# A change to a kernel

A Trainium2 kernel in raw Bass. Each change is traced through the code before it is run; then its result is given, and at the end why.

## The inputs

From the reference program:

~~~python
D_MODEL = 1024
BATCH = 1
SEQ = 512
DEPTH = 1
CHUNK = 64
Q_BLOCK = 128
FOX_HEADS = D_MODEL // 128
FOX_HD = 64
FOX_W = FOX_HEADS * FOX_HD
ML_HEADS = 4
ML_HD = D_MODEL // 8
ML_W = ML_HEADS * ML_HD
CONV_K = 4
N_MEM = 256
X_HEADS = 4
X_HD = D_MODEL // X_HEADS
D_FF = 4 * D_MODEL
N_BRANCH = 2
EPS = 1e-6
SPLIT_SIZES = (FOX_W, FOX_W, FOX_W, FOX_HEADS,
               2 * ML_W, ML_W, ML_W, ML_HEADS, ML_HEADS,
               N_BRANCH * D_MODEL)
IN_WIDTH = sum(SPLIT_SIZES)
SPLIT_POINTS = tuple(int(s) for s in np.cumsum(SPLIT_SIZES)[:-1])
kernel_name = "hybrid_fox_mlstm_gated_trunk"
_drawn_inputs = setup_inputs
def setup_inputs(seed: int = 0) -> dict:
    key = jax.random.key(seed)
    ks = jax.random.split(key, 32)
    f32 = jnp.float32
    def nrm(k, shape, fan_in):
        return jax.random.normal(k, shape, f32) * (fan_in ** -0.5)
    def gain(k, shape):
        return 1.0 + 0.02 * jax.random.normal(k, shape, f32)
    return {
        "x": jax.random.normal(ks[0], (BATCH, SEQ, D_MODEL), f32),
        "mem": jax.random.normal(ks[1], (BATCH, N_MEM, D_MODEL), f32),
        "norm_mix": gain(ks[2], (DEPTH, D_MODEL)),
        "norm_xattn": gain(ks[3], (DEPTH, D_MODEL)),
        "norm_mem": gain(ks[4], (DEPTH, D_MODEL)),
        "norm_mlp": gain(ks[5], (DEPTH, D_MODEL)),
        "w_in": nrm(ks[6], (DEPTH, D_MODEL, IN_WIDTH), D_MODEL),
        "b_fox_f": jax.random.uniform(ks[7], (DEPTH, FOX_HEADS), f32, 2.0, 5.0),
        "b_mlstm_i": 0.1 * jax.random.normal(ks[8], (DEPTH, ML_HEADS), f32),
        "b_mlstm_f": jax.random.uniform(ks[9], (DEPTH, ML_HEADS), f32, 3.0, 6.0),
        "b_gate": 0.01 * jax.random.normal(ks[10], (DEPTH, N_BRANCH * D_MODEL), f32),
        "conv_w": nrm(ks[11], (DEPTH, CONV_K, 2 * ML_W), CONV_K),
        "conv_b": 0.01 * jax.random.normal(ks[12], (DEPTH, 2 * ML_W), f32),
        "mlstm_norm": gain(ks[13], (DEPTH, ML_W)),
        "w_up_fox": nrm(ks[14], (DEPTH, FOX_W, D_MODEL), FOX_W),
        "w_up_mlstm": nrm(ks[15], (DEPTH, ML_W, D_MODEL), ML_W),
        "w_mix_out": nrm(ks[16], (DEPTH, D_MODEL, D_MODEL), D_MODEL),
        "w_xq": nrm(ks[17], (DEPTH, D_MODEL, D_MODEL), D_MODEL),
        "w_xkv": nrm(ks[18], (DEPTH, D_MODEL, 2 * D_MODEL), D_MODEL),
        "w_xo": nrm(ks[19], (DEPTH, D_MODEL, D_MODEL), D_MODEL),
        "w_mlp_in": nrm(ks[20], (DEPTH, D_MODEL, D_FF), D_MODEL),
        "w_mlp_out": nrm(ks[21], (DEPTH, D_FF, D_MODEL), D_FF),
        "norm_final": gain(ks[22], (D_MODEL,)),
    }
def setup_inputs(seed=0):
    import zlib
    import numpy as np
    out = dict(_drawn_inputs(seed))
    spreads = {}
    factors = {'norm_mix': 4.647,
     'norm_xattn': 8.0,
     'norm_mem': 8.0,
     'norm_mlp': 9.179,
     'b_mlstm_i': 64.0,
     'b_gate': 8.0,
     'conv_b': 24.327,
     'mlstm_norm': 8.0,
     'norm_final': 22.46}
    for name, (base, spread) in spreads.items():
        noise = np.random.default_rng([zlib.crc32(name.encode()), seed]).standard_normal(out[name].shape)
        drawn = base * np.exp(spread * noise) if base else spread * noise
        out[name] = __import__('jax').numpy.asarray(drawn.astype(out[name].dtype))
    for name, factor in factors.items():
        out[name] = (out[name] * factor).astype(out[name].dtype)
    return out
~~~

## The kernel

This version passes the check below. Parts that the changes do not touch are left out, as marked.

~~~python
from contextlib import ExitStack
import concourse.bass as bass
from concourse import mybir
F32 = mybir.dt.float32
F32R = mybir.dt.float32r
BF16 = mybir.dt.bfloat16
I32 = mybir.dt.int32
ALU = mybir.AluOpType
ACT = mybir.ActivationFunctionType
AX_X = mybir.AxisListType.X
P = 128
TOK = 512
NT = TOK // P
DM = 1024
KT = DM // P
FF = 4 * DM
MEM = 256
FOX_HEADS, FOX_HD = 8, 64
ML_HEADS, ML_HD = 4, 128
X_HEADS, X_HD = 4, 256
HALF_W = 512
CONV_K = 4
EPS = 1e-6
SEED = float(0x5F3759DF - 2 ** 30 - 2 ** 22)
HIDE = -1e30
C_FQ, C_FK, C_FV, C_FF = 0, 512, 1024, 1536
C_MQ, C_MK, C_MV, C_MO, C_MI, C_GF, C_GM = 1544, 2056, 2568, 3080, 3592, 3600, 4624
RING = 12
EDGE = 256
LOT = 4
STAGES = 3
WARM_UP = (6, 9)
LAST = FF // DM - 1
PRODUCTS = 7
PRODUCT = ((0, 0), (1, 0), (2, 0), (4, 2), (3, 1), (5, 3), (6, 0))
SUMMED = {1: (1, 0), 4: (2, 1), 2: (2, 0), 6: (3, 0)}
PAIRS = FOX_HEADS // 2
N_FOX = PAIRS * NT
N_ML = ML_HEADS * NT
N_X = X_HEADS * NT
X0 = N_ML
KB = 1024
ALIGN = 512
def make_units():
    u = [
        ("fox_v", "w_in", 0, KT, C_FV, NT),
        ("fox_q", "w_in", 0, KT, C_FQ, 4),
        ("fox_k", "w_in", 0, KT, C_FK, 4),
        ("conv_q", "w_in", 0, KT, C_MQ, 4),
        ("conv_k", "w_in", 0, KT, C_MK, 4),
        ("ml_v", "w_in", 0, KT, C_MV, NT),
        ("ml_o", "w_in", 0, KT, C_MO, 4),
        ("gate_fox0", "w_in", 0, KT, C_GF, 4),
        ("gate_ml0", "w_in", 0, KT, C_GM, 4),
        ("gate_fox1", "w_in", 0, KT, C_GF + HALF_W, 4),
        ("up_fox0", "w_up_fox", 0, 4, 0, 4),
        ("up_ml0", "w_up_mlstm", 0, 4, 0, 4),
        ("gate_ml1", "w_in", 0, KT, C_GM + HALF_W, 4),
        ("up_fox1", "w_up_fox", 0, 4, HALF_W, 4),
        ("up_ml1", "w_up_mlstm", 0, 4, HALF_W, 4),
        ("mix0", "w_mix_out", 0, KT, 0, NT),
        ("mix1", "w_mix_out", 0, KT, HALF_W, NT),
        ("mem_k0", "w_xkv", 0, KT, 0, 4),
        ("mem_k1", "w_xkv", 0, KT, HALF_W, 4),
        ("x_q0", "w_xq", 0, KT, 0, 4),
        ("x_q1", "w_xq", 0, KT, HALF_W, 4),
        ("mem_v0", "w_xkv", 0, KT, DM, MEM // P),
        ("mem_v1", "w_xkv", 0, KT, DM + HALF_W, MEM // P),
        ("x_out0", "w_xo", 0, KT, 0, NT),
        ("x_out1", "w_xo", 0, KT, HALF_W, NT),
    ]
    for r in range(FF // DM):
        u += [
            (f"mlp_in{2 * r}", "w_mlp_in", 0, KT, r * DM, 4),
            (f"mlp_in{2 * r + 1}", "w_mlp_in", 0, KT, r * DM + HALF_W, 4),
        ]
        if r < LAST:
            u.append((f"mlp_out{r}", "w_mlp_out", r * DM, 4 * PRODUCTS, 0, 2))
    u += [
        ("mlp_last0", "w_mlp_out", LAST * DM, KT, 0, NT),
        ("mlp_last1", "w_mlp_out", LAST * DM, KT, HALF_W, NT),
    ]
    return u
UNITS = make_units()
UNIT = {u[0]: n for n, u in enumerate(UNITS)}
# ... lines 86 to 108 left out
HALVES = make_halves()
HALF_AT = {h[:3]: i for i, h in enumerate(HALVES)}
FIRST_HALF = {h[0]: i for i, h in reversed(list(enumerate(HALVES)))}
def group_end(n, j):
    return HALF_AT[(n, j, UNITS[n][3] // 4 - 1)] + 1
def kind(n):
    return UNITS[n][0].rstrip("0123456789")
def order(n):
    return int(UNITS[n][0][len(kind(n)):] or 0)
def by_tokens(n):
    return kind(n) in ("fox_v", "ml_v", "mix", "mem_v", "x_out", "mlp_last")
def in_products(n):
    return UNITS[n][3] > KT
def unit_of(slab):
    return max(i for i in range(len(UNITS)) if SLAB0[i] <= slab)
# ... lines 124 to 154 left out
LOTS, LOT_OF, FREED, SUM_NO = make_lots()
LOADS = [sum(1 for x in LOTS[:i + 1] if x[3] == LOTS[i][3]) for i in range(len(LOTS))]
def free_after(pair):
    s = 2 * pair + 1 - RING
    if s < 0:
        return -1
    n = max(i for i in range(len(UNITS)) if SLAB0[i] <= s)
    return HALF_AT[(n, UNITS[n][5] - 1, (s - SLAB0[n]) // 4)]
def take_first(n, j):
    return kind(n) in ("up_fox", "up_ml") or UNITS[n][0] == "mem_v0" and j == 1
def make_steps():
    steps = []
    at = {}
    def before(h, *what):
        at.setdefault(h, ([], []))[0].extend(what)
    def after(h, *what):
        at.setdefault(h, ([], []))[1].extend(what)
    def first(name):
        return FIRST_HALF[UNIT[name]]
# ... lines 174 to 177 left out
    after(4, ("norm_turn", 3), ("norm_split", 3), ("split_weights", 4), ("split_weights", 5))
    before(first("fox_q") + 2, ("parameters", 0))
    before(first("fox_q") + 4, ("gates", 0))
    after(first("fox_q") + 4, ("gate_rows", 0))
    before(first("fox_k") - 2, ("gate_turn", 0))
    before(first("conv_q") - 4, ("decay", 0))
    h0 = first("conv_q") - 1
    pair_at = [h0 + 2 * t for t in range(N_FOX)]
    for t in range(N_FOX):
        before(pair_at[t] + 4, ("pair_turn", t))
    for t in range(N_FOX):
        before(pair_at[t] + 6, ("pair_values", t))
    for t in range(N_FOX):
        before(pair_at[t], ("pair_scores", t))
        after(pair_at[t], ("pair_exp", t))
        after(pair_at[t] + 1, ("pair_norm", t))
    for t in range(N_FOX):
        after(pair_at[t] + 4, ("pair_turned", t))
    place = [pair_at[-1] + 6 + t for t in range(X0)]
    for t in range(X0):
        before(place[t] + 4, ("values", t))
# ... lines 199 to 268 left out
    def second(p):
        n = unit_of(2 * p)
        return ((2 * p - SLAB0[n]) // 4 if kind(n).startswith("mlp") else p // 2) % 2 == 1
# ... lines 272 to 319 left out
def trunk(nc, x, mem, norm_mix, norm_xattn, norm_mem, norm_mlp, w_in, b_fox_f, b_mlstm_i, b_mlstm_f,
# ... lines 321 to 325 left out
    with ExitStack() as ctx:
        def sem(name):
            return ctx.enter_context(nc.semaphore(name))
        def sb(name, shape, dt=F32):
            return ctx.enter_context(nc.sbuf_tensor(name, shape, dt))
        ident = sb("ident", [P, P])
        ident_b = sb("ident_b", [P, P], BF16)
        hide_b = sb("hide_b", [P, P], BF16)
        rows = FOX_HEADS + ML_HEADS
# ... lines 335 to 338 left out
        param = sb("param", [P, n_param])
        conv_taps = param[:, 0:CONV_K * KT].rearrange("p (j c) -> p c j", j=CONV_K)
        conv_bias = param[:, CONV_K * KT:CONV_K * KT + KT]
        gate_bias = param[:, CONV_K * KT + KT:CONV_K * KT + 3 * KT]
        ml_gain = param[:, CONV_K * KT + 3 * KT:n_param]
        bias16 = sb("bias16", [P, 16])
        gate16 = sb("gate16", [P, NT, 16])
        w16_both = sb("w16_both", [P, KT, 48], F32R)
        soft16 = sb("soft16", [P, 3, NT, rows])
        forget = sb("forget", [P, NT, rows])
        enter = sb("enter", [P, NT, rows])
        c_tile = sb("c_tile", [P, NT, rows])
        c_all = sb("c_all", [P, NT, rows])
        stat = sb("stat", [P, 2, 8])
        first_sum, first_mean = sb("first_sum", [P, NT]), sb("first_mean", [P, NT])
        second_sum = sb("second_sum", [P, 1])
        gain_rows = sb("gain_rows", [KT, P])
        gain_col = sb("gain_col", [P, KT])
        first_bias = sb("first_bias", [P, NT])
        eps = sb("eps", [P, 1])
# ... lines 359 to 368 left out
        def at(name, kb, shape, dt=F32):
            return nc.alloc_sbuf_tensor_at(name, shape, dt, offset=a0 + int(kb * KB))
        stage = [at(f"stage{i}", -73 + 8 * i, [P, LOT, HALF_W]) for i in range(STAGES)]
        prob_b = at("prob_b", -57, [P, 2, TOK])
        decay = at("decay", -53, [P, P * NT * (NT + 1) // 2], F32R)
# ... lines 374 to 390 left out
        ml_h = at("ml_h", 66.25, [P, ML_HD * NT])
        ml_h2 = at("ml_h2", 68.25, [P, ML_HD * NT])
        gate_f = at("gate_f", 70.5, [P, KT, TOK])
        ml_th = at("ml_th", 86.5, [P, 4, TOK])
        w16 = at("w16", 94.5, [P, KT, 16])
        upto = at("upto", 86.5, [P, P])
        beyond = at("beyond", 87, [P, P])
        minus1 = at("minus1", 87.5, [P, P])
        ones = at("ones", 88, [P, P])
        x_tok = at("x_tok", 24, [P, NT, DM])
        scaled = at("scaled", 72, [P, 2, DM])
        row_a = at("row_a", 80, [P, DM])
        row_b = at("row_b", 92, [P, DM])
        act2_hi, act2_lo = at("act2_hi", 0, [P, KT, TOK], F32R), at("act2_lo", 16, [P, KT, TOK], F32R)
        mem_k = at("mem_k", 32, [P, KT, MEM])
        h_tok = at("h_tok", 40, [P, NT, DM])
        mem_hi, mem_lo = at("mem_hi", 56, [P, KT, MEM], F32R), at("mem_lo", 64, [P, KT, MEM], F32R)
        mem_v = at("mem_v", 84, [P, MEM // P, DM])
        mem_tok = at("mem_tok", 86.5, [P, MEM // P, DM])
# ... lines 410 to 419 left out
        two = [ctx.enter_context(nc.psum_tensor(f"bank{2 * i}", [P, 2, 512], F32)) for i in range(4)]
        bank = [two[i // 2][:, i % 2, :] for i in range(8)]
# ... lines 422 to 435 left out
        s_fold, s_combined = sem("s_fold"), sem("s_combined")
        s_half = sem("s_half")
        s_taken = [sem("s_taken0"), sem("s_taken1")]
        s_squares, s_scaled, s_nturn = sem("s_squares"), sem("s_scaled"), sem("s_nturn")
        s_nhigh, s_nlow = sem("s_nhigh"), sem("s_nlow")
        s_w16 = sem("s_w16")
        s_grows, s_gturn = sem("s_grows"), sem("s_gturn")
        s_gate = sem("s_gate")
        s_gabs, s_gexp, s_gln, s_forget = sem("s_gabs"), sem("s_gexp"), sem("s_gln"), sem("s_forget")
        s_rows, s_dhigh, s_dlow, s_sums = sem("s_rows"), sem("s_dhigh"), sem("s_dlow"), sem("s_sums")
        s_qhigh = sem("s_qhigh")
        s_fscore, s_fpeak, s_fexp, s_fprob = sem("s_fscore"), sem("s_fpeak"), sem("s_fexp"), sem("s_fprob")
        s_fturn, s_fpt, s_fvalue = sem("s_fturn"), sem("s_fpt"), sem("s_fvalue")
        s_score, s_peak, s_exp, s_prob = sem("s_score"), sem("s_peak"), sem("s_exp"), sem("s_prob")
        s_pturn, s_pt, s_value = sem("s_pturn"), sem("s_pt"), sem("s_value")
        s_yfh, s_yfl = sem("s_yfh"), sem("s_yfl")
        s_emt, s_hm = sem("s_emt"), sem("s_hm")
        s_numer = sem("s_numer")
        s_mturn, s_mgate, s_ymh, s_yml = sem("s_mturn"), sem("s_mgate"), sem("s_ymh"), sem("s_yml")
# ... lines 455 to 468 left out
        def taken(eng, g):
            eng.wait_ge(s_taken[g % 2], g // 2 + 1)
        def group_done(eng, g):
            n = max(i for i in range(len(UNITS)) if GROUP0[i] <= g)
            eng.wait_ge(s_half, group_end(n, g - GROUP0[n]))
        def unit_done(eng, name):
            n = UNIT[name]
            eng.wait_ge(s_half, group_end(n, UNITS[n][5] - 1))
        def task(t):
            h, i = t // NT, t % NT
            return h, i, P * (i + 1)
        def bank_of(g):
            j = g - GROUP0[UNIT["mlp_in0"]]
            return bank[6 + j % 2 if j in (2, 3) else g % 2]
        def stage_pair(pair):
            lot, e, _ = LOT_OF[pair]
            return stage[LOTS[lot][3]][:, 2 * e:2 * e + 2, :]
        def lot_landed(eng, lot):
            eng.wait_ge(s_lot[LOTS[lot][3]], 16 * LOADS[lot])
        def folds(r, q, m):
            return 2 * PRODUCTS * r + 2 * q + m + 1
        def x_bank(h, d):
            return bank[(6 if h < X_HEADS - 1 else 2) + d]
        def decay_at(i):
            return P * i * (i + 1) // 2
        n_norm = 3 * NT + 2
        def norm_source(n):
            if n < NT:
                return x_tok[:, n, :]
            if n < NT + 2:
                return mem_tok[:, n - NT, :]
            return h_tok[:, (n - NT - 2) % NT, :]
        def by_square_root(n):
            return n < NT or n >= 2 * NT + 2
        def seeds(n):
            return n + 1 if n < NT else n - NT - 1
        def norm_gains(n):
            return ((row_a, s_row_a, 1), (row_b, s_row_b, 1), (row_a, s_row_a, 2),
                    (row_b, s_row_b, 2))[0 if n < NT + 2 else 1 + (n - NT - 2) // NT]
        def gain_of(pair, d):
            n = unit_of(2 * pair)
            if UNITS[n][1] != "w_in":
                return None
            c = 2 * pair + d - SLAB0[n]
            return gain_col[:, c:c + 1]
        def norm_target(n, b):
            ks = slice(4 * b, 4 * b + 4)
            if n < NT:
                return act1_hi[:, ks, P * n:P * n + P], act1_lo[:, ks, P * n:P * n + P]
            if n < NT + 2:
                i = n - NT
                return mem_hi[:, ks, P * i:P * i + P], mem_lo[:, ks, P * i:P * i + P]
            i = (n - NT - 2) % NT
            if n < 2 * NT + 2:
                return act2_hi[:, ks, P * i:P * i + P], act2_lo[:, ks, P * i:P * i + P]
            return act1_hi[:, ks, P * i:P * i + P], act1_lo[:, ks, P * i:P * i + P]
        @block.sync
        def _(sp):
            def load_x(i):
                sp.dma_start(x_tok[:, i, :], x[P * i:P * i + P, :]).then_inc(s_xt[i], 16)
# ... lines 529 to 564 left out
        def _(pool):
            n = 0
            def fill(ins):
                nonlocal n
                ins.then_inc(s_const, 1)
                n += 1
# ... lines 571 to 577 left out
            fill(pool.memset(ident_b[:], 0.0))
            fill(pool.memset(hide_b[:], 0.0))
            fill(pool.memset(upto[:], 1.0))
            fill(pool.memset(beyond[:], -1.0))
            fill(pool.memset(minus1[:], -1.0))
            fill(pool.memset(pick_row[:], 0.0))
            fill(pool.memset(decay[:].bitcast(F32), 0.0))
            fill(pool.memset(conv_u[:], 0.0))
            fill(pool.memset(enter[:], 0.0))
            fill(pool.memset(w16_both[:].bitcast(F32), 0.0))
            pool.wait_ge(s_const, n)
            fill(pool.affine_select(out=ident_b[:], in_=ident_b[:], compare_op=ALU.not_equal, fill=1.0, base=0,
                                    pattern=[[-1, P]], channel_multiplier=1))
            fill(pool.affine_select(out=hide_b[:], in_=hide_b[:], compare_op=ALU.is_ge, fill=HIDE, base=0,
                                    pattern=[[-1, P]], channel_multiplier=1))
            fill(pool.affine_select(out=upto[:], in_=upto[:], compare_op=ALU.is_ge, fill=0.0, base=0,
                                    pattern=[[1, P]], channel_multiplier=-1))
            fill(pool.affine_select(out=beyond[:], in_=beyond[:], compare_op=ALU.is_gt, fill=0.0, base=0,
                                    pattern=[[-1, P]], channel_multiplier=1))
# ... lines 597 to 604 left out
            def small(dst, src):
                nonlocal n_small
                with nc.allow_non_contiguous_dma(reason="small parameters"):
                    pool.dma_start(dst, src, allow_slow_non_contiguous=True).then_inc(s_small, 16)
                n_small += 1
            pool.wait_ge(s_xt[NT - 1], 16)
# ... lines 611 to 623 left out
            def load_row(row, gains, s):
                pool.dma_start(row[:], gains.partition_broadcast(P)).then_inc(s, 16)
# ... lines 626 to 632 left out
        def _(act):
            def copy(dst, src, **k):
                return act.activation(dst, src, ACT.Copy, **k)
            def high_weights(pair):
# ... lines 637 to 646 left out
                if gain_of(pair, 0) is None:
                    copy(w_hi[:, r:r + 2, :], stage_pair(pair)).then_inc(s_high, 1)
                    return
                if pair == 0:
# ... lines 651 to 654 left out
            def take(g):
# ... lines 656 to 663 left out
                elif k == "fox_k":
                    copy(fk_hi[:, j, :], b[:]).then_inc(s_qhigh, 1)
                elif k == "fox_v":
                    copy(fox_v[:, j, :], b[:]).then_inc(free, 1)
# ... lines 668 to 729 left out
            def root_seed(n):
                st, i = stat[:, n % 2, :], (n - NT - 2) % NT
                if n < NT:
                    act.wait_ge(s_eps, 1)
                else:
                    act.wait_ge(s_bias, n - 2 * NT - 1 + n // (4 * NT + 1))
                act.wait_ge(s_squares, n + 1)
                act.activation(st[:, 5:6], st[:, 0:1], ACT.Sqrt, scale=1.0 / DM,
                               bias=eps[:] if n < NT else first_bias[:, i:i + 1]).then_inc(s_seed, 1)
# ... lines 739 to 752 left out
            def norm_second(n):
                act.wait_ge(s_edge, 1)
                c = slice(HALF_W, HALF_W + EDGE)
                act.activation(square[:, 0, c], norm_source(n)[:, c], ACT.Square, accum_out=second_sum[:])\
                    .then_inc(s_second_sum, 1)
            def result_half(n):
                act.wait_ge(s_root, n - n_norm + 1)
                act.activation(result[:, n % 2, 0:HALF_W], norm_source(n)[:, 0:HALF_W], ACT.Copy,
                               scale=stat[:, n % 2, 2:3]).then_inc(s_result[0], 1)
# ... lines 762 to 764 left out
            for step, n in steps:
# ... lines 766 to 786 left out
                elif step == "act_sums":
                    u = n % 4
                    act.wait_ge(s_asum, 3 * n + 1)
                    copy(act2_hi[:, 2 * u, TOK // 2:TOK], ff[:, 2 * u + 1, TOK // 2:TOK]).then_inc(s_sh, 1)
                    act.wait_ge(s_asum, 3 * n + 2)
                    copy(sa_hi[:, u, :], ff[:, 2 * u, :]).then_inc(s_sh, 1)
                    act.wait_ge(s_asum, 3 * n + 3)
                    copy(sb_hi[:, u, :], ff[:, 2 * u + 1, 0:TOK // 2]).then_inc(s_sh, 1)
                elif step == "conv_tanh":
                    act.wait_ge(s_acc, n + 1)
                    act.activation(conv_th[:, n % 2, :], conv_acc[:, n % 2, :], ACT.Tanh).then_inc(s_tanh, 1)
                elif step == "gate_rows":
                    act.wait_ge(s_gate, 1)
                    copy(gate_rows[:], bank[6][0:48, :]).then_inc(s_grows, 1)
                elif step == "gate_turn":
                    act.wait_ge(s_gabs, 1)
                    act.activation(soft16[:, 1], soft16[:, 0], ACT.Exp, scale=-1.0).then_inc(s_gexp, 1)
                    act.wait_ge(s_gexp, 1)
                    act.activation(soft16[:, 2], soft16[:, 1], ACT.Ln, bias=1.0).then_inc(s_gln, 1)
                elif step == "decay":
                    for i in range(NT):
                        act.wait_ge(s_rows, i + 1)
                        copy(decay[0:rows, decay_at(i):decay_at(i + 1)], bank[2 + i][0:rows, 0:P * (i + 1)])\
                            .then_inc(s_dhigh, 1)
                elif step == "pair_exp":
                    keys = P * (n % NT + 1)
                    act.wait_ge(s_fpeak, n + 1)
                    if n >= 2:
                        act.wait_ge(s_fturn, n - 1)
                    for d in range(2):
                        act.activation((prob, prob_b)[n % 2][:, d, 0:keys], bank[2 + d][:, 0:keys], ACT.Exp,
                                       bias=peak[:, d:d + 1],
                                       accum_out=pair_total[:, n % 2, d:d + 1]).then_inc(s_fexp, 1)
                elif step == "pair_turned":
                    keys = P * (n % NT + 1)
                    act.wait_ge(s_fturn, n + 1)
                    if n >= 1:
                        act.wait_ge(s_fvalue, n)
                    copy(prob_t[:, :, 0:keys], two[2][:, :, 0:keys]).then_inc(s_fpt, 1)
                elif step == "probs" and n < X0:
                    _, _, keys = task(n)
# ... lines 828 to 839 left out
                elif step == "turned" and n < X0:
# ... lines 841 to 844 left out
                    else:
                        act.wait_ge(s_fvalue, N_FOX)
                    copy(prob_t[:, n % 2, 0:keys], bank[4][:, 0:keys]).then_inc(s_pt, 1)
                elif step == "turned":
                    h, i = (n - X0) // NT, n % NT
# ... lines 850 to 852 left out
                elif step == "fox_split":
                    act.wait_ge(s_fvalue, NT * (n + 1))
                    copy(yf_hi[:, n, :], bank[6 + n % 2][:]).then_inc(s_yfh, 1)
                elif step == "ml_quotient":
                    act.wait_ge(s_prob, NT * (n + 1))
# ... lines 858 to 868 left out
                elif step == "x_split":
                    for d in range(2):
                        act.wait_ge(s_xv, 2 * n + d + 1)
                        copy(act2_hi[:, 2 * n + d, :], x_bank(n, d)[:]).then_inc(s_oh, 1)
        @block.vector
        def _(dve):
            links = [0]
            def link(ins):
                links[0] += 1
                ins.then_inc(s_chain, 1)
                dve.wait_ge(s_chain, links[0])
            def inverse_root(dst, half, tmp):
                link(dve.tensor_scalar(dst.bitcast(I32), half.bitcast(I32), -0.5, SEED, ALU.mult, ALU.add))
                for trip in range(3):
                    if dst.shape[1] == 1:
                        link(dve.scalar_tensor_tensor(tmp, dst, half, dst, ALU.mult, ALU.mult))
                    else:
                        link(dve.tensor_tensor(tmp, dst, dst, ALU.mult))
                        link(dve.tensor_tensor(tmp, tmp, half, ALU.mult))
                    link(dve.scalar_tensor_tensor(dst, tmp, 1.5, dst, ALU.add, ALU.mult))
            def root_of(n, dst, half, tmp, done=None):
                dve.wait_ge(s_seed, seeds(n))
                link(dve.reciprocal(dst, stat[:, n % 2, 5:6]))
                link(dve.scalar_tensor_tensor(tmp, dst, half, dst, ALU.mult, ALU.mult))
                ins = dve.scalar_tensor_tensor(dst, tmp, 1.5, dst, ALU.add, ALU.mult)
                if done:
                    ins.then_inc(s_root, 1)
                    dve.wait_ge(s_root, done)
                else:
                    link(ins)
            def half_mean_square(half, squares, width):
                link(dve.tensor_scalar(half, squares, -0.5 / width, -0.5 * EPS, ALU.mult, ALU.add))
            def low_weights(pair):
                dve.wait_ge(s_high, pair + 1)
                r = (2 * pair) % RING
                if gain_of(pair, 0) is None:
                    dve.tensor_tensor(w_lo[:, r:r + 2, :], stage_pair(pair), w_hi[:, r:r + 2, :].bitcast(F32),
                                      ALU.subtract).then_inc(s_low, 1)
                    return
                for d in range(2):
                    ins = dve.scalar_tensor_tensor(w_lo[:, r + d, :], stage_pair(pair)[:, d, :], gain_of(pair, d),
                                                   w_hi[:, r + d, :].bitcast(F32), ALU.mult, ALU.subtract)
                ins.then_inc(s_low, 1)
# ... lines 912 to 925 left out
            def quarter(h, c):
                return h_tok[:, 2 * h:2 * h + 2, HALF_W * c:HALF_W * (c + 1)]
# ... lines 928 to 941 left out
            def combine(t):
                dst, more = ((quarter(0, 0), p1), (p6[:], p1), (quarter(0, 1), p6), (quarter(0, 1), p5), (p7[:], p6),
                             (quarter(1, 1), p7), (quarter(1, 0), p7), (quarter(1, 1), p5))[t]
                if t == 0:
                    dve.wait_ge(s_fold, folds(LAST - 1, 6, 1))
                else:
                    dve.wait_ge(s_combined, t)
                dve.tensor_tensor(dst, dst, more[:], ALU.add).then_inc(s_combined, 1)
# ... lines 950 to 1028 left out
            def silu(c):
                dst = ml_q[:, c, :] if c < 4 else ml_k[:, c - 4, :]
                dve.wait_ge(s_tanh, c + 1)
                dve.scalar_tensor_tensor(dst, conv_th[:, c % 2, :], 1.0, conv_acc[:, c % 2, :], ALU.add, ALU.mult)\
                   .then_inc(s_silu, 1)
# ... lines 1034 to 1046 left out
            def first_root_bias(i):
                dve.tensor_scalar(first_bias[:, i:i + 1], first_mean[:, i:i + 1], -2.0, None, ALU.mult)\
                   .then_inc(s_bias, 1)
            def norm_first(n):
                i = (n - NT - 2) % NT
                dve.wait_ge(s_first_sum, n - NT - 1)
                half_mean_square(first_mean[:, i:i + 1], first_sum[:, i:i + 1], DM)
                if by_square_root(n):
                    first_root_bias(i)
                if n >= n_norm:
                    row, s_row, loads = norm_gains(n)
                    dve.wait_ge(s_row, 16 * loads)
                    first = norm_source(n)[:, 0:HALF_W]
                    link(dve.tensor_tensor(first, first, row[:, 0:HALF_W], ALU.mult))
            def take_first(g):
                dve.wait_ge(s_half, len(HALVES) - 2)
                dst = h_tok[:, NT - 1, HALF_W:HALF_W + EDGE]
                dve.tensor_tensor(dst, bank[g % 2][:, 0:EDGE], dst, ALU.add).then_inc(s_edge, 1)
            def norm_second(n):
                i = NT - 1
                dve.wait_ge(s_second_sum, 1)
                link(dve.scalar_tensor_tensor(first_mean[:, i:i + 1], second_sum[:], -0.5 / DM, first_mean[:, i:i + 1],
                                              ALU.mult, ALU.add))
                first_root_bias(i)
# ... lines 1071 to 1087 left out
            for step, n in steps:
# ... lines 1089 to 1110 left out
                elif step == "norm_split":
                    for b in range(2):
                        hi, lo = norm_target(n, b)
                        dve.wait_ge(s_nhigh, 2 * n + b + 1)
                        src = bank[2 + 2 * (n % 2) + b][:].rearrange("p (k t) -> p k t", k=4)
                        dve.tensor_tensor(lo, src, hi.bitcast(F32), ALU.subtract).then_inc(s_nlow, 1)
                elif step == "parameters":
                    dve.wait_ge(s_pturned, 1)
                    dve.tensor_scalar(param[:], bank[6][:, 0:n_param], 0.5, None, ALU.mult).then_inc(s_prep, 1)
                    dve.wait_ge(s_small, 16 * N_SMALL)
                    dve.wait_ge(s_const, N_CONST)
                    w16_hi, w16_lo = w16_both[:, :, 0:16], w16_both[:, :, 32:48]
                    link(dve.tensor_tensor(w16[:], w16[:], gain_col[:].unsqueeze(2).to_broadcast([P, KT, 16]), ALU.mult))
                    link(dve.tensor_copy(w16_hi, w16[:]))
                    dve.tensor_tensor(w16_lo, w16[:], w16_hi.bitcast(F32), ALU.subtract).then_inc(s_w16, 1)
                elif step == "conv_silu":
                    silu(n)
                elif step == "gate_turn":
                    dve.wait_ge(s_gturn, 1)
                    b16 = bias16[:].unsqueeze(1).to_broadcast([P, NT, 16])
                    link(dve.tensor_tensor(gate16[:], bank[7][:, 0:16 * NT].rearrange("p (i g) -> p i g", g=16),
                                           b16, ALU.add))
                    f = gate16[:, :, 0:rows]
                    dve.scalar_tensor_tensor(soft16[:, 0], f, -1.0, f, ALU.mult, ALU.max).then_inc(s_gabs, 1)
                    dve.wait_ge(s_gln, 1)
                    link(dve.tensor_scalar(soft16[:, 1], f, -1.0, 0.0, ALU.mult, ALU.max))
                    link(dve.tensor_tensor(forget[:], soft16[:, 1], soft16[:, 2], ALU.add))
                    dve.wait_ge(s_const, N_CONST)
                    dve.tensor_copy(enter[:, :, FOX_HEADS:rows], gate16[:, :, rows:16]).then_inc(s_forget, 1)
                elif step == "decay":
                    for i in range(NT):
                        dve.wait_ge(s_dhigh, i + 1)
                        dve.tensor_tensor(decay[32:32 + rows, decay_at(i):decay_at(i + 1)],
                                          bank[2 + i][0:rows, 0:P * (i + 1)],
                                          decay[0:rows, decay_at(i):decay_at(i + 1)].bitcast(F32),
                                          ALU.subtract).then_inc(s_dlow, 1)
                    dve.wait_ge(s_dlow, NT)
                    dve.tensor_copy(decay[64:P, :], decay[0:64, :].bitcast(F32)).then_inc(s_dlow, 1)
                    dve.wait_ge(s_sums, 1)
                    link(dve.tensor_scalar(c_tile[:], bank[6][:, 0:NT * rows].rearrange("p (i g) -> p i g", i=NT),
                                           -1.0, None, ALU.mult))
                    link(dve.tensor_scalar(c_all[:], bank[6][:, 64:64 + NT * rows].rearrange("p (i g) -> p i g", i=NT),
                                           -1.0, None, ALU.mult))
                elif step == "pair_exp":
                    dve.wait_ge(s_fscore, n + 1)
                    dve.tensor_reduce(peak[:], two[1][:, :, 0:P * (n % NT + 1)], AX_X, ALU.max, negate=True)\
                       .then_inc(s_fpeak, 1)
                elif step == "pair_norm":
# ... lines 1159 to 1161 left out
                    for d in range(2):
                        p = (prob, prob_b)[n % 2][:, d, 0:keys]
                        dve.tensor_scalar(p, p, inv[:, d:d + 1], None, ALU.mult).then_inc(s_fprob, 1)
                elif step == "probs" and n >= X0:
                    i2 = n % 2
# ... lines 1167 to 1171 left out
                    p = x_prob[:, i2, :]
                    dve.tensor_scalar(p, p, inv[:, i2:i2 + 1], None, ALU.mult).then_inc(s_prob, 1)
                elif step == "probs":
                    h, i, keys = task(n)
# ... lines 1176 to 1180 left out
                    dve.tensor_tensor(ml_m[:, i2, 1:2], c_tile[:, i, row:row + 1], ml_top[:, h, i:i + 1],
                                      ALU.subtract).then_inc(s_peak, 1)
                    dve.wait_ge(s_exp, n + 1)
                    if n >= 2:
# ... lines 1185 to 1216 left out
                elif step == "ml_split":
# ... lines 1218 to 1221 left out
                    dve.scalar_tensor_tensor(ym_lo[:, n, :], ml_h2[:], ml_gain[:, n:n + 1],
                                             ym_hi[:, n, :].bitcast(F32), ALU.mult, ALU.subtract).then_inc(s_yml, 1)
                elif step == "merge_split":
                    dve.wait_ge(s_merh, n + 1)
# ... lines 1226 to 1233 left out
        def _(pe):
# ... lines 1235 to 1315 left out
            def norm_turn(n):
                if n == 0:
                    pe.wait_ge(s_const, N_IDENT)
                if n >= 2:
                    pe.wait_ge(s_nlow, 2 * (n - 1))
                for b in range(2):
                    pe.wait_ge(s_scaled, 2 * n + b + 1)
                    for q in range(4):
                        k = 4 * b + q
                        ins = pe.transpose(bank[2 + 2 * (n % 2) + b][:, P * q:P * q + P],
                                           scaled[:, n % 2, P * k:P * k + P], ident[:])
                    ins.then_inc(s_nturn, 1)
            def gates():
                pe.wait_ge(s_const, N_CONST)
                pe.wait_ge(s_w16, 1)
                pe.wait_ge(s_nlow, 2 * NT)
                pe.wait_ge(s_prep, 1)
                for k in range(KT):
                    if k == KT - 1:
                        pe.matmul(bank[6][0:16, :], w16_both[:, k, 0:16], act1_lo[:, k, :], start=False, stop=False)
                    ins = pe.matmul(bank[6][0:48, :], w16_both[:, k, :], act1_hi[:, k, :], start=(k == 0),
                                    stop=(k == KT - 1))
                    if k < KT - 1:
                        pe.matmul(bank[6][0:16, :], w16_both[:, k, 0:16], act1_lo[:, k, :], start=False, stop=False)
                ins.then_inc(s_gate, 1)
            def decays():
                pe.wait_ge(s_forget, 1)
                for i in range(NT):
                    for j in range(i + 1):
                        dst = bank[2 + i][0:rows, P * j:P * j + P]
                        pe.matmul(dst, enter[:, j, :], ident[:], start=True, stop=False)
                        for u in range(j, max(i, j + 1)):
                            m = upto if j == i else beyond if u == j else minus1
                            ins = pe.matmul(dst, forget[:, u, :], m[:], start=False, stop=(u == max(i, j + 1) - 1))
                    ins.then_inc(s_rows, 1)
                for i in range(NT):
                    pe.matmul(bank[6][:, rows * i:rows * i + rows], upto[:], forget[:, i, :], start=True, stop=True)
                for i in range(NT):
                    for u in range(i + 1):
                        ins = pe.matmul(bank[6][:, 64 + rows * i:64 + rows * i + rows],
                                        (upto if u == i else ones)[:], forget[:, u, :],
                                        start=(u == 0), stop=(u == i))
                ins.then_inc(s_sums, 1)
            def pair_scores(t):
                p, i = t // NT, t % NT
                keys, tok = P * (i + 1), slice(P * i, P * i + P)
                cols = slice(decay_at(i), decay_at(i) + keys)
                if t == 0:
                    pe.wait_ge(s_dlow, NT + 1)
                if i == 0:
                    taken(pe, GROUP0[UNIT["fox_k"]] + p)
                if t >= 1:
                    pe.wait_ge(s_fexp, 2 * t)
                for q in range(4):
                    for d in range(2):
                        r = slice(FOX_HD * d, FOX_HD * d + FOX_HD)
                        still = pick[r, 2 * p + d:2 * p + d + 1].to_broadcast([FOX_HD, P]) if q == 3 else (fq_hi, fq_hi, fq_lo)[q][r, p, tok]
                        moving = decay[r, cols] if q == 3 else (fk_hi, fk_lo, fk_hi)[q][r, p, 0:keys]
                        pe.matmul(bank[2 + d][:, 0:keys], still, moving, start=(q == 0), stop=False)
                for d in range(2):
                    ins = pe.matmul(bank[2 + d][:, P * i:keys], ident_b[:], hide_b[:], start=False, stop=True)
                ins.then_inc(s_fscore, 1)
            def pair_turn(t):
                i = t % NT
                pe.wait_ge(s_fprob, 2 * (t + 1))
                if t >= 1:
                    pe.wait_ge(s_fpt, t)
                for d in range(2):
                    for j in range(i + 1):
                        ins = pe.transpose(bank[4 + d][:, P * j:P * j + P], (prob, prob_b)[t % 2][:, d, P * j:P * j + P],
                                           ident[:])
                ins.then_inc(s_fturn, 1)
            def pair_values(t):
                p, i = t // NT, t % NT
                pe.wait_ge(s_fpt, t + 1)
# ... lines 1391 to 1402 left out
            def scores(t):
# ... lines 1404 to 1406 left out
                if t == 0:
                    pe.wait_ge(s_silu, KT)
                    pe.wait_ge(s_fpt, N_FOX)
                    pe.wait_ge(s_fexp, 2 * N_FOX)
                else:
                    pe.wait_ge(s_prob, t)
# ... lines 1413 to 1415 left out
                pe.matmul(s[:, 0:keys], pick[0:64, FOX_HEADS + h:FOX_HEADS + h + 1].to_broadcast([64, P]), decay[0:64, cols], start=True, stop=False)
                pe.matmul(s[:, P * i:keys], ident_b[:], hide_b[:], start=False, stop=True).then_inc(s_score, 1)
            def x_scores(t):
                h, i = (t - X0) // NT, t % NT
                if i == 0:
                    n = UNIT[f"x_q{h // 2}"]
                    taken(pe, GROUP0[n] + 2 * (h % 2) + 1)
                    taken(pe, GROUP0[n] + 2 * (h % 2))
                    pe.wait_ge(s_nlow, 2 * (2 * NT + 2))
                pe.wait_ge(s_exp, t - 1)
                for d in range(2):
                    ins = pe.matmul(bank[2 + t % 2][:, 0:MEM], x_q[:, 2 * h + d, P * i:P * i + P],
                                    mem_k[:, 2 * h + d, :], start=(d == 0), stop=(d == 1))
                ins.then_inc(s_score, 1)
            def turn(t):
                pe.wait_ge(s_prob, t + 1)
                if t < X0:
                    keys, src, dst = task(t)[2], prob[:, t % 2, :], bank[4]
                    if t >= 1:
                        pe.wait_ge(s_pt, t)
                else:
                    keys, src, dst = MEM, x_prob[:, t % 2, :], bank[4 + t % 2]
                    pe.wait_ge(s_pt, t - 1)
                for j in range(keys // P):
                    ins = pe.transpose(dst[:, P * j:P * j + P], src[:, P * j:P * j + P], ident[:])
                ins.then_inc(s_pturn, 1)
# ... lines 1442 to 1454 left out
            def ml_turn(h):
                pe.wait_ge(s_hm, h + 1)
                for i in range(NT):
                    ins = pe.transpose(bank[6 + h % 2][:, P * i:P * i + P], ml_h[:, P * i:P * i + P], ident[:])
                ins.then_inc(s_mturn, 1)
            def x_values(h):
                pe.wait_ge(s_pt, X0 + NT * (h + 1))
                n = UNIT[f"mem_v{h // 2}"]
                taken(pe, GROUP0[n] + 1)
                taken(pe, GROUP0[n])
                if 0 < h < X_HEADS - 1:
                    pe.wait_ge(s_ol, 2 * h)
                if h == X_HEADS - 1:
                    pe.wait_ge(s_exp, X0 + N_X)
                for d in range(2):
                    col = X_HD * h + P * d
                    for j in range(MEM // P):
                        ins = pe.matmul(x_bank(h, d)[:], mem_v[:, j, col:col + P], x_prob_t[:, h, j, :],
                                        start=(j == 0), stop=(j == 1))
                    ins.then_inc(s_xv, 1)
# ... lines 1475 to 1478 left out
            pe.wait_ge(s_const, N_IDENT)
            pe.transpose(bank[4][:, 0:KT], gain_rows[:], ident[0:KT, 0:KT]).then_inc(s_gains_turned, 1)
            for _ in range(WARM_UP[1]):
                pe.matmul(bank[7][:, 0:P], ones[:], ones[:], start=True, stop=True)
# ... lines 1483 to 1509 left out
                elif step == "turn":
                    turn(n)
                elif step == "values":
                    values(n)
                elif step == "ml_turn":
                    ml_turn(n)
                elif step == "x_values":
                    x_values(n)
N_SMALL = 6
N_CONST = 22
N_IDENT = 3
_INS = ["x", "mem", "norm_mix", "norm_xattn", "norm_mem", "norm_mlp", "w_in", "b_fox_f", "b_mlstm_i",
        "b_mlstm_f", "b_gate", "conv_w", "conv_b", "mlstm_norm", "w_up_fox", "w_up_mlstm", "w_mix_out",
        "w_xq", "w_xkv", "w_xo", "w_mlp_in", "w_mlp_out", "norm_final"]
def kernel(**inputs):
    import numpy as np
    import concourse.bacc as bacc
    from concourse.bass_utils import run_bass_kernel_spmd
    nc = bacc.Bacc("TRN2", target_bir_lowering=False, num_devices=1)
    arrays, args = {}, []
    for name in _INS:
# ... lines 1531 to 1534 left out
        args.append(nc.dram_tensor(f"in_{name}", a.shape, F32, kind="ExternalInput").ap())
    args.append(nc.dram_tensor("out_0", (TOK, DM), F32, kind="ExternalOutput").ap())
# ... lines 1537 to 1540 left out
~~~

## The check

Each version is built for the chip and then run in the instruction-level simulator with its race detector on. The run must end, and the outputs must be finite and agree with the reference within bounds. A version can fail by a data race, a semaphore race, a deadlock, NaN or inf, wrong values, a read of memory that it has not written, or a refusal by the build. The simulator fills memory that was never written with NaN and refuses most reads of bytes that still belong to an earlier tile. The race detector takes semaphore waits and drains, with what follows from them, as order. Queue order serves between TensorE's matmuls and transposes, except in the row-tile case below; on another engine it does not order a compute instruction's write after an earlier compute instruction's read, whatever the distance. It also counts as data races, when nothing orders them, two engines on one PSUM bank and 32-partition quadrant, reads included; two matmuls from different row tiles of one tiling mode into one bank and quadrant; and two Pool instructions in which different Q7 cores both read or both write the same 16 partitions, the cores being counted from each operand's start partition. A wait on an engine's compute instruction covers its earlier compute instructions. Most reads of SBUF or PSUM bytes last written under another tensor's name are refused, padding included.

## Change 1, to the kernel above

~~~diff
--- before.py
+++ after.py
@@ -39,6 +39,7 @@
 N_ML = ML_HEADS * NT
 N_X = X_HEADS * NT
 X0 = N_ML
+DECAY_TILES = [(i, j) for i in range(NT) for j in range(i)] + [(i, i) for i in range(NT)]
 KB = 1024
 ALIGN = 512
 def make_units():
@@ -184,9 +185,9 @@
     h0 = first("conv_q") - 1
     pair_at = [h0 + 2 * t for t in range(N_FOX)]
     for t in range(N_FOX):
+        before(pair_at[t] + 6, ("pair_values", t))
+    for t in range(N_FOX):
         before(pair_at[t] + 4, ("pair_turn", t))
-    for t in range(N_FOX):
-        before(pair_at[t] + 6, ("pair_values", t))
     for t in range(N_FOX):
         before(pair_at[t], ("pair_scores", t))
         after(pair_at[t], ("pair_exp", t))
@@ -345,8 +346,7 @@
         gate16 = sb("gate16", [P, NT, 16])
         w16_both = sb("w16_both", [P, KT, 48], F32R)
         soft16 = sb("soft16", [P, 3, NT, rows])
-        forget = sb("forget", [P, NT, rows])
-        enter = sb("enter", [P, NT, rows])
+        late = sb("late", [P, 2])
         c_tile = sb("c_tile", [P, NT, rows])
         c_all = sb("c_all", [P, NT, rows])
         stat = sb("stat", [P, 2, 8])
@@ -397,6 +397,8 @@
         beyond = at("beyond", 87, [P, P])
         minus1 = at("minus1", 87.5, [P, P])
         ones = at("ones", 88, [P, P])
+        forget = at("forget", 88.5, [P, NT + 2, 32])
+        enter = at("enter", 89.5, [P, NT, 32])
         x_tok = at("x_tok", 24, [P, NT, DM])
         scaled = at("scaled", 72, [P, 2, DM])
         row_a = at("row_a", 80, [P, DM])
@@ -442,6 +444,7 @@
         s_grows, s_gturn = sem("s_grows"), sem("s_gturn")
         s_gate = sem("s_gate")
         s_gabs, s_gexp, s_gln, s_forget = sem("s_gabs"), sem("s_gexp"), sem("s_gln"), sem("s_forget")
+        s_late = sem("s_late")
         s_rows, s_dhigh, s_dlow, s_sums = sem("s_rows"), sem("s_dhigh"), sem("s_dlow"), sem("s_sums")
         s_qhigh = sem("s_qhigh")
         s_fscore, s_fpeak, s_fexp, s_fprob = sem("s_fscore"), sem("s_fpeak"), sem("s_fexp"), sem("s_fprob")
@@ -491,6 +494,11 @@
             return bank[(6 if h < X_HEADS - 1 else 2) + d]
         def decay_at(i):
             return P * i * (i + 1) // 2
+        def decay_tile(i, j):
+            return decay[:, decay_at(i) + P * j:decay_at(i) + P * j + P]
+        def decay_sums(i, j):
+            r, q = (i, 0) if i == j else (j, i - 1 - j)
+            return bank[2 if i == j else 3][32 * r:32 * r + rows, P * q:P * q + P]
         n_norm = 3 * NT + 2
         def norm_source(n):
             if n < NT:
@@ -584,6 +592,7 @@
             fill(pool.memset(decay[:].bitcast(F32), 0.0))
             fill(pool.memset(conv_u[:], 0.0))
             fill(pool.memset(enter[:], 0.0))
+            fill(pool.memset(forget[:], 0.0))
             fill(pool.memset(w16_both[:].bitcast(F32), 0.0))
             pool.wait_ge(s_const, n)
             fill(pool.affine_select(out=ident_b[:], in_=ident_b[:], compare_op=ALU.not_equal, fill=1.0, base=0,
@@ -804,10 +813,12 @@
                     act.wait_ge(s_gexp, 1)
                     act.activation(soft16[:, 2], soft16[:, 1], ACT.Ln, bias=1.0).then_inc(s_gln, 1)
                 elif step == "decay":
-                    for i in range(NT):
-                        act.wait_ge(s_rows, i + 1)
-                        copy(decay[0:rows, decay_at(i):decay_at(i + 1)], bank[2 + i][0:rows, 0:P * (i + 1)])\
-                            .then_inc(s_dhigh, 1)
+                    for i, j in DECAY_TILES:
+                        if i == j:
+                            act.wait_ge(s_rows, 2)
+                        else:
+                            act.wait_ge(s_late, 2)
+                        copy(decay_tile(i, j)[0:rows, :], decay_sums(i, j)).then_inc(s_dhigh, 1)
                 elif step == "pair_exp":
                     keys = P * (n % NT + 1)
                     act.wait_ge(s_fpeak, n + 1)
@@ -1134,17 +1145,21 @@
                     dve.scalar_tensor_tensor(soft16[:, 0], f, -1.0, f, ALU.mult, ALU.max).then_inc(s_gabs, 1)
                     dve.wait_ge(s_gln, 1)
                     link(dve.tensor_scalar(soft16[:, 1], f, -1.0, 0.0, ALU.mult, ALU.max))
-                    link(dve.tensor_tensor(forget[:], soft16[:, 1], soft16[:, 2], ALU.add))
                     dve.wait_ge(s_const, N_CONST)
+                    link(dve.tensor_tensor(forget[:, 0:NT, 0:rows], soft16[:, 1], soft16[:, 2], ALU.add))
                     dve.tensor_copy(enter[:, :, FOX_HEADS:rows], gate16[:, :, rows:16]).then_inc(s_forget, 1)
                 elif step == "decay":
-                    for i in range(NT):
-                        dve.wait_ge(s_dhigh, i + 1)
-                        dve.tensor_tensor(decay[32:32 + rows, decay_at(i):decay_at(i + 1)],
-                                          bank[2 + i][0:rows, 0:P * (i + 1)],
-                                          decay[0:rows, decay_at(i):decay_at(i + 1)].bitcast(F32),
-                                          ALU.subtract).then_inc(s_dlow, 1)
-                    dve.wait_ge(s_dlow, NT)
+                    dve.wait_ge(s_rows, 1)
+                    link(dve.tensor_copy(late[:], bank[4][:, 0:2]))
+                    dve.tensor_scalar(bank[3][0:64, P:2 * P], bank[3][0:64, 0:P], late[0:64, 0:1], None, ALU.add)\
+                       .then_inc(s_late, 1)
+                    dve.tensor_scalar(bank[3][0:32, 2 * P:3 * P], bank[3][0:32, 0:P], late[0:32, 1:2], None, ALU.add)\
+                       .then_inc(s_late, 1)
+                    for n_tile, (i, j) in enumerate(DECAY_TILES):
+                        dve.wait_ge(s_dhigh, n_tile + 1)
+                        dve.tensor_tensor(decay_tile(i, j)[32:32 + rows, :], decay_sums(i, j),
+                                          decay_tile(i, j)[0:rows, :].bitcast(F32), ALU.subtract).then_inc(s_dlow, 1)
+                    dve.wait_ge(s_dlow, len(DECAY_TILES))
                     dve.tensor_copy(decay[64:P, :], decay[0:64, :].bitcast(F32)).then_inc(s_dlow, 1)
                     dve.wait_ge(s_sums, 1)
                     link(dve.tensor_scalar(c_tile[:], bank[6][:, 0:NT * rows].rearrange("p (i g) -> p i g", i=NT),
@@ -1340,28 +1355,27 @@
                 ins.then_inc(s_gate, 1)
             def decays():
                 pe.wait_ge(s_forget, 1)
-                for i in range(NT):
-                    for j in range(i + 1):
-                        dst = bank[2 + i][0:rows, P * j:P * j + P]
-                        pe.matmul(dst, enter[:, j, :], ident[:], start=True, stop=False)
-                        for u in range(j, max(i, j + 1)):
-                            m = upto if j == i else beyond if u == j else minus1
-                            ins = pe.matmul(dst, forget[:, u, :], m[:], start=False, stop=(u == max(i, j + 1) - 1))
+                gates_in = enter[:].rearrange("p i r -> p (i r)")
+                from_tile = [forget[:, u:u + NT, :].rearrange("p i r -> p (i r)") for u in range(3)]
+                for b, m in ((3, beyond), (2, upto)):
+                    dst = bank[b][:, 0:P]
+                    pe.matmul(dst, gates_in, ident[:], start=True, stop=False)
+                    ins = pe.matmul(dst, from_tile[0], m[:], start=False, stop=True)
+                    if b == 3:
+                        pe.matmul(bank[4][:, 0:2], from_tile[1], minus1[:, 0:2], start=True, stop=False)
+                        ins = pe.matmul(bank[4][:, 1:2], from_tile[2], minus1[:, 0:1], start=False, stop=True)
                     ins.then_inc(s_rows, 1)
-                for i in range(NT):
-                    pe.matmul(bank[6][:, rows * i:rows * i + rows], upto[:], forget[:, i, :], start=True, stop=True)
-                for i in range(NT):
-                    for u in range(i + 1):
-                        ins = pe.matmul(bank[6][:, 64 + rows * i:64 + rows * i + rows],
-                                        (upto if u == i else ones)[:], forget[:, u, :],
-                                        start=(u == 0), stop=(u == i))
+                pe.matmul(bank[6][:, 0:NT * rows], upto[:], forget[:, 0:NT, 0:rows], start=True, stop=True)
+                for u in range(NT):
+                    ins = pe.matmul(bank[6][:, 64 + rows * u:64 + NT * rows], (ones if u else upto)[:],
+                                    forget[:, 0:NT - u, 0:rows], start=(u == 0), stop=(u == NT - 1))
                 ins.then_inc(s_sums, 1)
             def pair_scores(t):
                 p, i = t // NT, t % NT
                 keys, tok = P * (i + 1), slice(P * i, P * i + P)
                 cols = slice(decay_at(i), decay_at(i) + keys)
                 if t == 0:
-                    pe.wait_ge(s_dlow, NT + 1)
+                    pe.wait_ge(s_dlow, len(DECAY_TILES) + 1)
                 if i == 0:
                     taken(pe, GROUP0[UNIT["fox_k"]] + p)
                 if t >= 1:
@@ -1516,7 +1530,7 @@
                 elif step == "x_values":
                     x_values(n)
 N_SMALL = 6
-N_CONST = 22
+N_CONST = 23
 N_IDENT = 3
 _INS = ["x", "mem", "norm_mix", "norm_xattn", "norm_mem", "norm_mlp", "w_in", "b_fox_f", "b_mlstm_i",
         "b_mlstm_f", "b_gate", "conv_w", "conv_b", "mlstm_norm", "w_up_fox", "w_up_mlstm", "w_mix_out",
~~~

### Trace

1. The diff, hunk by hunk.
- `DECAY_TILES`: (1,0),(2,0),(2,1),(3,0),(3,1),(3,2),(0,0),(1,1),(2,2),(3,3).
- `make_steps`: `pair_values` is now listed before `pair_turn`; `prob_t`, `s_fpt`, `s_fturn`, banks 4-5.
- `forget`, `enter` leave `sb`; `late` [P,2] is added.
- `forget` [P,6,32] at 88.5 KiB, `enter` [P,4,32] at 89.5 KiB.
- New semaphore `s_late`.
- `decay_tile`, `decay_sums`: diagonal tiles in bank 2, the others in bank 3, at partition 32r.
- Pool memset of `forget`.
- ACT `decay`: ten copies, waits on `s_rows` 2 or `s_late` 2.
- DVE: `s_const` wait moved above the `forget` write; `late` from bank 4; two adds in bank 3; ten subtracts.
- PE `decays`: banks 3, 4, 2, then bank 6; `pair_scores` waits `s_dlow` 11.
- `N_CONST` 23.

2. Step order. At `pair_at[t]+6` the PE list is `pair_values(t)`, `pair_turn(t+1)`, `pair_scores(t+3)`. Does a wait come before its producer? `pair_values(t)` needs `s_fpt >= t+1`, from `pair_turned(t)`, placed after `pair_at[t]+4`. That needs `s_fturn >= t+1` (turn(t), earlier) and `s_fvalue >= t` (values(t-1), issued at `pair_at[t]+4`). `pair_turn(t+1)` needs the same `s_fpt >= t+1` and `s_fprob` from `pair_norm(t+1)` at `pair_at[t]+3`. Every producer stands earlier, so there is no cycle. The body of `pair_values` is partly left out.

3. Placement and first writes. `forget` is 6·32·4 = 768 B, so 88.5 to 89.25 KiB; `enter` is 512 B, 89.5 to 90. Both clear `ones` (88 to 88.5) and `row_b` (92), and lie inside `ml_th` and `mem_tok`, as `upto` to `ones` do. The first writes of `ml_th` and `mem_tok` are left out; their units come after `conv_q`. Both new tensors are wholly memset under their own names before `pool.wait_ge(s_const, n)`. One more `fill` gives 23. DVE now waits for 23 before writing `forget`. PE's `s_forget` wait rests on a later DVE instruction and covers that write.

4. `s_late`, `s_rows`, `s_dlow` counts. `s_rows` reaches 1 after the bank 4 matmul, which follows bank 3's, and 2 after bank 2's. `s_late` reaches 2. `s_dlow` counts ten subtracts plus the copy, 11, matching `pair_scores`. `late` is written by the linked copy before it serves as a scalar.

5. The two adds in bank 3. Both read columns 0:128 and write 128:256 and 256:384. Neither reads what the other writes. They are fp32 writes with one PSUM tensor input, and the pointer scalar is in SBUF. The earlier users of banks 2-3 are the `norm_split` reads, ordered by `gates()` with `pe.wait_ge(s_nlow, 2 * NT)`, then `s_rows`.

6. Values of the decay tiles. Bank 3 rows 32j..32j+11 hold enter_j plus beyond·forget_j, which is tile (j+1, j). `late[32j+r, 0]` is minus the sum of forget tile j+1. `late[32j+r, 1]` is minus the sums of tiles j+1 and j+2, accumulated on a bit set by the `start=True` matmul. Tile (3,1): r=1, q=1, adds tile 2, as the old u=2 term did. Tile (3,0): q=2, adds tiles 1 and 2. Slots 4 and 5 of `forget` are zeros, so the slices `u:u+NT` stay in bounds. The diagonal is enter plus upto·forget, as before.

7. Bank 6 cumulative sums. Old: output tile i = upto·forget_i + Σ_{u<i} ones·forget_u. New: u=0 writes columns 64:112 with upto·forget_i. u=1 adds ones·forget_0..2 to tiles 1..3, u=2 adds forget_0..1 to tiles 2..3, u=3 adds forget_0 to tile 3. Tile 3 receives forget_2, forget_1, forget_0, which is the same sum. The second `start=True` clears bits over columns 0:48 but keeps their data, and nothing accumulates there afterwards. The strided moving operand steps 32 elements within a partition, which is a free-dimension step.

8. ACT and DVE on the decay banks. Previously each i had its own bank `2+i`: DVE read bank 2+i after `s_dhigh >= i+1` while ACT moved to bank 3+i. The new placement:
- n=0, (1,0): bank 3, partitions 0:12, columns 0:128.
- n=1, (2,0): r=0, q=1, bank 3, partitions 0:12, columns 128:256.
- n=2, (2,1): bank 3, partitions 32:44, columns 0:128.
- n=3, (3,0): bank 3, partitions 0:12, columns 256:384.
- n=4, (3,1): partitions 32:44. n=5, (3,2): partitions 64:76.
- n=6..9: bank 2, partitions 0, 32, 64, 96.

ACT: `act.wait_ge(s_late, 2)` then `copy(decay_tile(i, j)[0:rows, :], decay_sums(i, j)).then_inc(s_dhigh, 1)`. DVE: `dve.wait_ge(s_dhigh, n_tile + 1)` then a `tensor_tensor` reading `decay_sums(i, j)`.

Is ACT's read for n=1 ordered against DVE's read for n=0? DVE n=0 waits `s_dhigh >= 1`, which covers only ACT copy 0. ACT copy 1 waits only `s_late >= 2`, already met, and that covers DVE's two adds, which precede the subtract. ACT has no wait on `s_dlow` in this loop. So two engines read bank 3, quadrant 0, with no order either way. The Trainium skill, page "PSUM — Partial Sum Buffer", states that a ScalarE read with a VectorE read on one bank and quadrant collides even at disjoint columns. The check counts exactly this as a data race. DVE n=0 and n=1 are likewise unordered with ACT n=3, and DVE n=2 with ACT n=4 in quadrant 1. The diagonal tiles occupy four different quadrants of bank 2, so they do not collide.

9. PE against the readers. PE's bank 2 matmuls may run while DVE reads bank 4 and writes bank 3; the banks differ. ACT reads bank 2 after `s_rows` 2, and DVE after `s_dhigh >= 7`, which follows it. ACT's bank 3 reads follow `s_late`, hence `s_rows` 1. `pair_scores(0)` overwrites banks 2-3 after `s_dlow >= 11`, which covers all DVE reads and, through `s_dhigh` 10, all ACT reads.

10. Operand partitions. Reads of 12 partitions start at 0, 32, 64 or 96, with outputs at 0 or 32. The DVE subtract has one SBUF input only, so the rule on two SBUF inputs in different quadrants does not apply. PSUM input at 64 or 96 with output at 0 is new on ACT; the Trainium skill does not say that this is refused. The one-column fp32 matmul into `bank[4][:, 1:2]` is element-aligned. A build refusal here is a remote possibility, unsupported by a stated rule.

11. Weighing. Step order, counts, first writes and values close. The fault in step 8 stems from missing semaphore order and holds on every schedule: DVE's subtract for (1,0) and ACT's copy for (2,0) share bank 3, quadrant 0. A build refusal would come earlier but has no stated ground. The forecast is that the race detector reports a PSUM bank conflict in the `decay` step.

Verdict before the run: it fails with a data race (chance of passing: 4 in 100).

### Result

The version failed with a data race.

~~~text
PsumBankConflict: PSUM bank conflict (core 0): DVE READ(bank2) and the earlier Activation READ(bank2) both use PSUM bank 3, partitions 0-31, and nothing orders them: the earlier instruction is Activation instruction #63 and engine DVE is only synchronized with Activation instructions through #60.
Prior Instruction I-494 : ACT Activation wait:S[s_late]>=2 out=[dt.float32r@decay_53_set+768:[[1280, 12], [1, 128]]] in=[dt.float32@bank2_set+768:[[1024, 12], [1, 128]], 0, 1, 0] func=ActivationFunctionType.Copy  update:S[s_dhigh]++1
Current Instruction I-2125 : DVE TensorTensor wait:S[s_dhigh]>=1 out=[dt.float32r@decay_53_set+41088:[[1280, 12], [1, 128]]] in=[dt.float32@bank2_set+512:[[1024, 12], [1, 128]], dt.float32@decay_53_set+128:[[1280, 12], [1, 128]]] op=AluOpType.subtract  update:S[s_dlow]++1
~~~

## Trying a fix

Step 8 found it: Activation #63, in +768, is tile (3,0); DVE I-2125, in +512, is tile (1,0), waiting only `s_dhigh` 1, hence #60. Bank 3 subtracts must follow all six bank 3 copies; raising DVE's wait covers every such pair in quadrants 0 and 1.

~~~diff
--- before.py
+++ after.py
@@ -1157,5 +1157,5 @@
                        .then_inc(s_late, 1)
                     for n_tile, (i, j) in enumerate(DECAY_TILES):
-                        dve.wait_ge(s_dhigh, n_tile + 1)
+                        dve.wait_ge(s_dhigh, max(n_tile + 1, NT * (NT - 1) // 2))
                         dve.tensor_tensor(decay_tile(i, j)[32:32 + rows, :], decay_sums(i, j),
                                           decay_tile(i, j)[0:rows, :].bitcast(F32), ALU.subtract).then_inc(s_dlow, 1)
~~~

NT * (NT - 1) // 2 is 6, so each bank 3 subtract follows ACT's last read there; diagonal pairs stay in separate quadrants of bank 2. ACT's ten copies need only `s_late` and `s_rows`, both produced before these waits, so no cycle arises, and counts stay 10 and 11. The remaining risk is a fault the conflict hid: unprinted users of 88.5 to 90 KiB, or values. Steps 3, 6 and 7 make that small. Chance of passing: 87 in 100.

The patched version passed the check.

The pass confirms that waiting for all six off-diagonal copies cures the fault in the simulator (not run on a chip), and that the diagonal tiles may keep their one-by-one waits, each in its own quadrant of bank 2. The overlap of off-diagonal subtracts with later bank 3 copies is given up, slightly more than quadrants require: quadrant 0 needs a count of 4, quadrant 1 a count of 5.

## Why change 1 failed

The rule is in the Trainium skill, "PSUM — Partial Sum Buffer": two engines on one bank and quadrant collide, reads at disjoint columns included. In the original kernel, following ScalarE one copy at a time sufficed because each `i` had its own `bank[2 + i]`. By that page a chip would be harmed whenever the reads overlap: status 1004 and wrong data (not run).

The trace in hindsight. The forecast was right, and steps 8 and 11 decided it. Step 11 put forward the copy for (2,0); the message names the copy for (3,0), a pair that step 8 also listed. Step 8's reading of the diagonal tiles holds too: they passed with their per-tile waits. Step 10's doubt is settled: the build accepted those operands. The patched version bears out steps 2 to 7 in the simulator. Step 2 rested partly on left-out `pair_values`; step 3's timing of `ml_th` and `mem_tok` was inferred from left-out lines.

To carry over. When a change packs tiles that had separate PSUM banks into one bank, list bank and quadrant per tile. Then check that a per-tile wait between ScalarE and VectorE still keeps one engine's later reads away from the other's current read of the same bank and quadrant.
